# Reordering the ScalarE and VectorE work for the first units of the second feed-forward block

A Trainium2 kernel in raw Bass, reviewed for correctness before it was run.

## The reference

~~~python
import jax, jax.numpy as jnp
from jax import lax
import numpy as np
D_MODEL = 1024
BATCH = 1
SEQ = 512
DEPTH = 1
D_MIX = D_MODEL
GLA_WIDTH = D_MIX // 2
GLA_HEADS = 4
GLA_DV = GLA_WIDTH // GLA_HEADS
GLA_DK = GLA_DV // 2
GLA_KW = GLA_HEADS * GLA_DK
GLA_GATE_RANK = 16
GLA_TAU = 16.0
GLA_CHUNK = 64
ATT_WIDTH = D_MIX - GLA_WIDTH
ATT_HEADS = 8
ATT_HD = ATT_WIDTH // ATT_HEADS
ROT_DIM = ATT_HD // 4
ROPE_THETA = 500000.0
DILATED_PATTERNS = ((128, 1), (512, 4), (2048, 16))
ATT_BLOCK = 128
D_FF = 2816
EPS = 1e-6
IN_SIZES = (GLA_KW, GLA_KW, GLA_WIDTH, GLA_WIDTH, GLA_GATE_RANK, ATT_WIDTH, ATT_WIDTH, ATT_WIDTH)
D_IN = GLA_KW * 2 + GLA_WIDTH * 2 + GLA_GATE_RANK + ATT_WIDTH * 3
kernel_name = "hymba_gla_dilated_macaron_layer"
def rms_norm(x, g):
    xf = x.astype(jnp.float32)
    y = xf * lax.rsqrt(jnp.mean(xf * xf, axis=-1, keepdims=True) + EPS)
    return (y * g.astype(jnp.float32)).astype(x.dtype)
def swiglu(x, w1, w3, w2):
    return (jax.nn.silu(x @ w1) * (x @ w3)) @ w2
def rope_tables(positions):
    inv_freq = ROPE_THETA ** (-jnp.arange(0, ROT_DIM, 2, dtype=jnp.float32) / ROT_DIM)
    ang = positions.astype(jnp.float32)[..., None] * inv_freq
    return jnp.cos(ang)[:, :, None, :], jnp.sin(ang)[:, :, None, :]
def rope_partial(t, cos, sin):
    half = ROT_DIM // 2
    cos = cos.astype(t.dtype)
    sin = sin.astype(t.dtype)
    t1 = t[..., :half]
    t2 = t[..., half:ROT_DIM]
    return jnp.concatenate([t1 * cos - t2 * sin, t2 * cos + t1 * sin, t[..., ROT_DIM:]], axis=-1)
def gla_chunked(q, k, v, log_a):
    B, H, S, dk = q.shape
    dv = v.shape[-1]
    n = S // GLA_CHUNK
    def chunks(t):
        return t.astype(jnp.float32).reshape(B, H, n, GLA_CHUNK, t.shape[-1])
    q, k, v, g = chunks(q), chunks(k), chunks(v), chunks(log_a)
    b = jnp.cumsum(g, axis=3)
    b_last = b[:, :, :, -1:, :]
    q_dec = q * jnp.exp(b)
    k_inv = k * jnp.exp(-b)
    k_tail = k * jnp.exp(b_last - b)
    causal = jnp.tril(jnp.ones((GLA_CHUNK, GLA_CHUNK), dtype=bool))
    a = jnp.where(causal, jnp.einsum('bhnid,bhnjd->bhnij', q_dec, k_inv), 0.0)
    o_intra = jnp.einsum('bhnij,bhnje->bhnie', a, v)
    u = jnp.einsum('bhnjd,bhnje->bhnde', k_tail, v)
    decay = jnp.exp(b_last[:, :, :, 0, :])
    def step(state, inp):
        dec_c, u_c = inp
        return dec_c[..., None] * state + u_c, state
    init = jnp.zeros((B, H, dk, dv), jnp.float32)
    _, s_prev = lax.scan(step, init, (jnp.moveaxis(decay, 2, 0), jnp.moveaxis(u, 2, 0)))
    s_prev = jnp.moveaxis(s_prev, 0, 2)
    o_inter = jnp.einsum('bhnid,bhnde->bhnie', q_dec, s_prev)
    return (o_intra + o_inter).reshape(B, H, S, dv)
def dilated_branch(q, k, v, window, dilation):
    B, H, S, hd = q.shape
    L = S // dilation
    span = window // dilation
    nb = -(-L // ATT_BLOCK)
    Lp = nb * ATT_BLOCK
    def to_blocks(t):
        t = t.reshape(B, H, L, dilation, hd).transpose(0, 1, 3, 2, 4)
        t = jnp.pad(t, ((0, 0), (0, 0), (0, 0), (0, Lp - L), (0, 0)))
        return t.reshape(B, H, dilation, nb, ATT_BLOCK, hd)
    qb, kb, vb = to_blocks(q), to_blocks(k), to_blocks(v)
    shift = ((0, 0), (0, 0), (0, 0), (1, 0), (0, 0), (0, 0))
    kk = jnp.concatenate([jnp.pad(kb[:, :, :, :-1], shift), kb], axis=4)
    vv = jnp.concatenate([jnp.pad(vb[:, :, :, :-1], shift), vb], axis=4)
    s = jnp.einsum('bhrnqd,bhrnkd->bhrnqk', qb, kk).astype(jnp.float32)
    blk = jnp.arange(nb)[:, None, None]
    qi = jnp.arange(ATT_BLOCK)[None, :, None] + ATT_BLOCK
    ki = jnp.arange(2 * ATT_BLOCK)[None, None, :]
    dist = qi - ki
    mask = (dist >= 0) & (dist <= span) & (blk * ATT_BLOCK + ki - ATT_BLOCK >= 0)
    s = jnp.where(mask, s, -jnp.inf)
    m = jnp.max(s, axis=-1, keepdims=True)
    p = jnp.exp(s - m)
    den = jnp.sum(p, axis=-1, keepdims=True)
    o = jnp.einsum('bhrnqk,bhrnkd->bhrnqd', p.astype(v.dtype), vv).astype(jnp.float32) / den
    lse = (m + jnp.log(den))[..., 0]
    o = o.reshape(B, H, dilation, Lp, hd)[:, :, :, :L].transpose(0, 1, 3, 2, 4).reshape(B, H, S, hd)
    lse = lse.reshape(B, H, dilation, Lp)[:, :, :, :L].transpose(0, 1, 3, 2).reshape(B, H, S)
    return o, lse
def dilated_attention(q, k, v):
    outs, lses = [], []
    for window, dilation in DILATED_PATTERNS:
        o, lse = dilated_branch(q, k, v, window, dilation)
        outs.append(o)
        lses.append(lse)
    w = jax.nn.softmax(jnp.stack(lses, axis=0), axis=0)
    return jnp.sum(w[..., None] * jnp.stack(outs, axis=0), axis=0)
def setup_inputs(seed: int = 0) -> dict:
    key = jax.random.key(seed)
    ks = jax.random.split(key, 20)
    f32 = jnp.float32
    def nrm(k, shape, fan_in):
        return jax.random.normal(k, shape, f32) * (fan_in ** -0.5)
    def gain(k, shape):
        return 1.0 + 0.02 * jax.random.normal(k, shape, f32)
    x = jax.random.normal(ks[0], (BATCH, SEQ, D_MODEL), f32)
    positions = jnp.broadcast_to(jnp.arange(SEQ, dtype=jnp.int32)[None, :], (BATCH, SEQ))
    return {
        "x": x,
        "positions": positions,
        "ffn1_norm": gain(ks[1], (DEPTH, D_MODEL)),
        "ffn1_w1": nrm(ks[2], (DEPTH, D_MODEL, D_FF), D_MODEL),
        "ffn1_w3": nrm(ks[3], (DEPTH, D_MODEL, D_FF), D_MODEL),
        "ffn1_w2": nrm(ks[4], (DEPTH, D_FF, D_MODEL), D_FF),
        "mix_norm": gain(ks[5], (DEPTH, D_MODEL)),
        "w_in": nrm(ks[6], (DEPTH, D_MODEL, D_IN), D_MODEL),
        "gla_w_a2": nrm(ks[7], (DEPTH, GLA_GATE_RANK, GLA_KW), GLA_GATE_RANK),
        "gla_b_a": 0.01 * jax.random.normal(ks[8], (DEPTH, GLA_KW), f32),
        "gla_out_norm": gain(ks[9], (DEPTH, GLA_WIDTH)),
        "att_out_norm": gain(ks[10], (DEPTH, ATT_WIDTH)),
        "w_out": nrm(ks[11], (DEPTH, D_MIX, D_MODEL), D_MIX),
        "ffn2_norm": gain(ks[12], (DEPTH, D_MODEL)),
        "ffn2_w1": nrm(ks[13], (DEPTH, D_MODEL, D_FF), D_MODEL),
        "ffn2_w3": nrm(ks[14], (DEPTH, D_MODEL, D_FF), D_MODEL),
        "ffn2_w2": nrm(ks[15], (DEPTH, D_FF, D_MODEL), D_FF),
        "final_norm": gain(ks[16], (D_MODEL,)),
    }
def reference(x, positions, ffn1_norm, ffn1_w1, ffn1_w3, ffn1_w2, mix_norm, w_in, gla_w_a2, gla_b_a,
              gla_out_norm, att_out_norm, w_out, ffn2_norm, ffn2_w1, ffn2_w3, ffn2_w2, final_norm):
    B, S, _ = x.shape
    cos, sin = rope_tables(positions)
    offsets = []
    acc = 0
    for size in IN_SIZES[:-1]:
        acc += size
        offsets.append(acc)
    for l in range(DEPTH):
        x = x + 0.5 * swiglu(rms_norm(x, ffn1_norm[l]), ffn1_w1[l], ffn1_w3[l], ffn1_w2[l])
        h = rms_norm(x, mix_norm[l])
        proj = h @ w_in[l]
        gq, gk, gv, gr, ga, aq, ak, av = jnp.split(proj, offsets, axis=-1)
        def heads(t, nh):
            return t.reshape(B, S, nh, -1).transpose(0, 2, 1, 3)
        log_a = jax.nn.log_sigmoid((ga @ gla_w_a2[l] + gla_b_a[l]).astype(jnp.float32)) / GLA_TAU
        o_gla = gla_chunked(heads(gq, GLA_HEADS) * (GLA_DK ** -0.5), heads(gk, GLA_HEADS),
                            heads(gv, GLA_HEADS), heads(log_a, GLA_HEADS))
        o_gla = rms_norm(o_gla, gla_out_norm[l].reshape(GLA_HEADS, 1, GLA_DV))
        o_gla = o_gla.transpose(0, 2, 1, 3).reshape(B, S, GLA_WIDTH).astype(x.dtype) * jax.nn.silu(gr)
        q = rope_partial(aq.reshape(B, S, ATT_HEADS, ATT_HD), cos, sin) * (ATT_HD ** -0.5)
        k = rope_partial(ak.reshape(B, S, ATT_HEADS, ATT_HD), cos, sin)
        v = av.reshape(B, S, ATT_HEADS, ATT_HD)
        o_att = dilated_attention(q.transpose(0, 2, 1, 3), k.transpose(0, 2, 1, 3), v.transpose(0, 2, 1, 3))
        o_att = o_att.transpose(0, 2, 1, 3).reshape(B, S, ATT_WIDTH)
        o_att = rms_norm(o_att, att_out_norm[l]).astype(x.dtype)
        x = x + jnp.concatenate([o_gla, o_att], axis=-1) @ w_out[l]
        x = x + 0.5 * swiglu(rms_norm(x, ffn2_norm[l]), ffn2_w1[l], ffn2_w3[l], ffn2_w2[l])
    return rms_norm(x, final_norm)
_drawn_inputs = setup_inputs
def setup_inputs(seed=0):
    import zlib
    import numpy as np
    out = dict(_drawn_inputs(seed))
    spreads = {}
    factors = {'ffn1_norm': 4.655,
     'gla_b_a': 25.91,
     'gla_out_norm': 156.916,
     'att_out_norm': 87.273,
     'ffn2_norm': 25.359,
     'final_norm': 23.348}
    for name, (base, spread) in spreads.items():
        noise = np.random.default_rng([zlib.crc32(name.encode()), seed]).standard_normal(out[name].shape)
        drawn = base * np.exp(spread * noise) if base else spread * noise
        out[name] = __import__('jax').numpy.asarray(drawn.astype(out[name].dtype))
    for name, factor in factors.items():
        out[name] = (out[name] * factor).astype(out[name].dtype)
    return out
~~~

## The kernel before

This version passed the check below.

Parts that the change does not touch are left out, as marked.

~~~python
import math
from contextlib import ExitStack
import numpy as np
import concourse.bass as bass
from concourse import mybir
F32 = mybir.dt.float32
F32R = mybir.dt.float32r
I32 = mybir.dt.int32
U32 = mybir.dt.uint32
ALU = mybir.AluOpType
ACT = mybir.ActivationFunctionType
P = 128
D = 1024
S = 512
KC = D // P
ST = S // P
D_FF = 2816
FT = D_FF // P
PARTS = ((0, 12), (12, 22))
GLA_W, GLA_H, GLA_DV, GLA_DK, GLA_KW, GLA_RANK, CHUNK = 512, 4, 128, 64, 256, 16, 64
ATT_W, ATT_H, HD, ROT = 512, 8, 64, 16
NCH = S // CHUNK
EPS = 1e-6
THETA = 500000.0
PATTERNS = ((128, 1), (512, 4), (2048, 16))
GQ, GK, GV, GR, GA, AQ, AK, AV = 0, 256, 512, 1024, 1536, 1552, 2064, 2576
T_GQ, T_GK, T_GR, T_AQ, T_AK, T_GA = 0, 2, 4, 8, 9, 16
UP_W, A_W, V_W = 2 * D, 2 * D, 4 * S
FFN_UNITS = FT + 2 * KC
FFN_TILES = 2 * FT + 2 * KC
MIX_UNITS = 4 + 2 + 2 + 4 + 4
GA_COLS = 32
MIX_TILES = 1 + 16 + 8 + 8
BANK_CREDIT = 4
LAST_KC = PARTS[1][1] - PARTS[1][0]
LAST_UNITS, STAIR = LAST_KC // 2, 4
WARM = 9
FIRST_SQUARES = 3
SEVEN = {(0, 0): (5, 6, 7, 8, 9, 10, 11), (0, 12): tuple(range(10)), (2, 0): tuple(range(3, 12)),
         (2, 12): tuple(range(10))}
TOKEN_SUMS = {0: {1: (1,), 2: (2, 3)}, 2: {0: (2, 3)}}
PAIRS = KC // 2
QUAD = 4 * P
B22_AT, B21_AT, B11_AT, B12_AT = 0, QUAD, 2 * QUAD, 3 * QUAD
UP_AT = {(0, 0): B11_AT, (0, 1): B12_AT, (1, 0): B21_AT, (1, 1): B22_AT}
G_FFN1, G_MIX, G_FFN2, G_FINAL, G_GLA, G_ATT, G_BA = 0, 8, 16, 24, 32, 36, 40
N_GAINS = 42
C_ID, C_ONE, C_FREQ, C_SGN, C_EPS = 0, 128, 256, 257, 258
N_CONST = 259
M_STRIP, M_TRI, M_SCAN = 0, 512, 1024
N_MASKS = 1536
ATT_TILES = ((0, 1), (2,), (3,))
PER_PAIR = len(ATT_TILES)
ATT_STEPS = PER_PAIR * ATT_H // 2
HALF = S // 2
PROB_BUFS = 3
MOVES = 16
MOVES_BEFORE = {2: range(0, 5), 3: range(5, 11), 4: range(11, MOVES)}
SHARED_FROM = 8
NORM = {0: 0, 2: 2}
OUT_BANKS = (0, 1, 4, 5, 2, 3, 6, 7)
OUT_GROUP = 4
TILE_STEPS = (0, 1, 2, 4, 5, 7)
HEAD_STEPS = (0, 0, 1, 1, 2, 3, 4, 4, 5, 6)
PART_STEPS = (7, 8, 10, 11, 12, 13, 13, 14)
MAGIC = 1.5 * 2.0 ** 23
TWO_PI = (6.28125, 0.00193500518798828125, 2 * math.pi - 6.28125 - 0.00193500518798828125)
SCORE_SCALE = HD ** -0.5
FAR = -1e30
def layer_program(nc, xw_dram, positions, gains_in, up1, down1, w_proj, w_ga, w_v, w_a2, w_o, up2, down2,
                  const_in, masks_in, final_gain, out):
    ctx = ExitStack()
    with ctx:
        def sb(name, shape, dt=F32, scope=ctx):
            return scope.enter_context(nc.sbuf_tensor(name, shape, dt))
        def sem(name):
            return ctx.enter_context(nc.semaphore(name))
# ... lines 78 to 180 left out
        ps = [ctx.enter_context(nc.psum_tensor(f"bank{b}", [P, S], F32)) for b in range(8)]
# ... lines 182 to 218 left out
        att_sq_split = sem("att_sq_split")
        tile_done = sem("tile_done")
        tile_out = sem("tile_out")
        v_half = sem("v_half")
# ... lines 223 to 313 left out
        U_LAST = 2 * FFN_UNITS + MIX_UNITS - KC
        N_UNITS = U_LAST + LAST_UNITS
        T_LAST = 2 * FFN_TILES + MIX_TILES - KC
# ... lines 317 to 335 left out
        def in_tokens(layer, kind, a):
            return layer == 2 and kind == "down" and a > 0
        def ffn_phases(u0, t0):
            out = []
            for a, b in PARTS:
                out.append(("up", u0, t0, b - a, a))
                u0, t0 = u0 + b - a, t0 + 2 * (b - a)
                out.append(("down", u0, t0, KC, a))
                u0, t0 = u0 + KC, t0 + KC
            return out
        def hidden(phase):
# ... lines 347 to 464 left out
        def _(act):
            def split(u, i, size):
                act.wait_ge(w_in[u % 2], 16 * (u // 2 + 1) + 16 * i)
                nc.scalar.activation(w_hi[slot_of(u)][:, 0:size], raw[u % 2][:, 0:size], ACT.Copy).then_inc(w_round, 1)
            def round_raw(u, side):
                act.wait_ge(w_in[u % 2], 16 * (u // 2 + 1))
                hi = w_hi[(first_half[u] + side) % 2]
# ... lines 472 to 474 left out
                else:
                    nc.scalar.activation(hi[:, 0:QUAD], raw[u % 2][:, B22_AT:B22_AT + QUAD], ACT.Copy)
            def round_sums(u, side):
                act.wait_ge(w_sums, 4 * sevens.index(u) + 4)
                hi = w_hi[(first_half[u] + side) % 2]
# ... lines 480 to 482 left out
            def round_half(m):
                u, side = halves[m]
                if u in sevens:
                    round_raw(u, side)
                    round_sums(u, side)
                else:
                    split(u, 0, unit_size(u))
            def split_next(u, i, tiles):
                if isinstance(i, int):
                    u, i = u + 2 * i, 0
                    if split_count(u) + 1 < len(halves):
                        act.wait_ge(tile_done, tiles)
                        round_half(split_count(u) + 1)
                else:
                    act.wait_ge(tile_done, tiles)
                    split(u + 2, i, unit_size(u + 2))
            def round_h(layer, m, col):
# ... lines 500 to 514 left out
            def move_blocks(n):
# ... lines 516 to 521 left out
                ).then_inc(x_moved, 16)
            def scale_pair(layer, p):
                done, gain = PAIRS * (layer // 2) + p, G_FFN2 if layer else G_FFN1
                if p:
# ... lines 526 to 532 left out
                ins.then_inc(h_scaled, 1)
            def round_pair(layer, p):
                act.wait_ge(sums_step, 3 * (PAIRS * (layer // 2) + p) + 3)
                nc.scalar.activation(tok_sums[1 + layer // 2][:, p, 0, :, :], spare(4, 8), ACT.Copy).then_inc(sums_round, 1)
            def ffn(layer, base, tbase, g_hi, gate, prod, next_gain):
                gb = FT * (layer // 2)
                for kind, u0, t0, n, a in ffn_phases(base, tbase):
                    def silu(f):
                        if u0 + f in sevens:
                            act.wait_ge(gate_scaled, sevens.index(u0 + f) + 1)
                        else:
                            act.wait_ge(tile_out, BANK_CREDIT + t0 + 2 * f + 1)
                        nc.scalar.activation(gate[:], gate[:], ACT.Silu).then_inc(silu_done, 1)
                    def round_g(f):
                        if u0 + f in sevens:
                            act.wait_ge(up_half, 2 * sevens.index(u0 + f) + 2)
                        act.wait_ge(tile_out, BANK_CREDIT + t0 + 2 * f + 2)
                        nc.scalar.activation(g_hi[:, f, :], prod[:], ACT.Copy).then_inc(g_round, 1)
                    def snap(f, term):
                        s, bank = sevens.index(u0 + f), 2 * (f % 2)
                        act.wait_ge(term_done, 4 * s + term + 1)
                        if term == 0 and s >= 2:
                            act.wait_ge(gate_scaled, s - 1)
                        if term == 0 and layer == 0 and a:
                            act.wait_ge(ang_sin, 2)
                        if term == 1 and s:
                            act.wait_ge(up_half, 2 * s - 1)
                        where = (ps[bank + 1][:, 0:HALF], ps[bank][:, HALF:S], ps[bank + 1][:, 0:HALF],
                                 ps[bank + 1][:, 0:HALF])[term]
                        to = (snap_gate[s % 2][:, 0:HALF], snap_up[:, 0:HALF], snap_gate[s % 2][:, HALF:S],
                              snap_up[:, HALF:S])[term]
                        nc.scalar.activation(to, where, ACT.Copy).then_inc(snap_taken, 1)
                    def up_phase():
                        made = TOKEN_SUMS[layer] if a == 0 else {}
                        for f in range(n + 1):
                            seven = f < n and u0 + f in sevens
                            pairs, coming = made.get(f - 1, ()), made.get(f, ())
                            if u0 == 0 and f == 2:
                                silu(0)
                                split_next(1, 0, t0 + 4)
                                round_pair(0, 0)
                                round_g(0)
                            elif u0 == 0 and f == 1:
                                scale_pair(0, coming[0])
                                continue
                            turning = seven and f and u0 + f - 1 not in sevens
                            if f:
                                if not turning and (u0 + f - 1 not in sevens or f == n):
                                    silu(f - 1)
                                if f == n:
                                    round_g(f - 1)
                                if not (u0 == 0 and f == 2):
                                    split_next(u0 + f - 1, 0, t0 + 2 * f)
                            if seven:
                                snap(f, 0)
                            if turning or f and u0 + f - 1 in sevens and f < n:
                                silu(f - 1)
                            if seven:
                                snap(f, 1)
                                snap(f, 2)
                            if f:
                                if pairs:
                                    round_pair(layer, pairs[0])
                                if f < n:
                                    round_g(f - 1)
                                for p in pairs[1:]:
                                    scale_pair(layer, p)
                                    round_pair(layer, p)
                            if coming:
                                scale_pair(layer, coming[0])
                            if seven:
                                v, side = halves[first_half[u0 + f] + 2]
                                act.wait_ge(seven_half, sevens.index(u0 + f) + 1)
                                if v in sevens:
                                    round_raw(v, side)
                                    snap(f, 3)
                                    round_sums(v, side)
                                else:
                                    split(v, 0, unit_size(v))
                                    snap(f, 3)
                    def down(i, j):
                        m = 2 * i + j
                        if a:
                            act.wait_ge(tile_out, BANK_CREDIT + t0 + m + 1)
                            if layer == 0:
                                round_h(1, m, next_gain)
                            square_x(layer + 1, m)
                            if layer == 0 and isinstance(i, int) and m == KC - 1:
                                round_squares(1)
                        split_next(u0 + j, i, t0 + m + 1)
                    if in_tokens(layer, kind, a):
                        continue
                    if kind == "up":
                        if a == 0:
                            n_sum = NORM[layer]
                            round_squares(n_sum)
                            if layer:
                                split_next(u0 - 1, 0, t0)
                                round_pair(layer, 0)
                                scale_pair(layer, 1)
                            else:
                                scale_pair(0, 0)
                            act.wait_ge(sums_done, n_sum + 1)
                            nc.scalar.activation(rstd[:], ps[6][:], ACT.Ln, bias=const[:, C_EPS:C_EPS + 1],
                                                 scale=1.0 / D).then_inc(sums_out, 1)
                            act.wait_ge(sums_out, n_sum + 1)
                            nc.scalar.activation(rstd[:], rstd[:], ACT.Exp, scale=-0.5).then_inc(rstd_done, 1)
                            if layer:
                                round_pair(layer, 1)
                        up_phase()
                        continue
                    with act.Fori(0, n // 2 - 1) as i:
                        for j in range(2):
                            down(i, j)
                    for j in range(2):
                        if j and layer == 0 and a:
                            nc.scalar.activation(wa2_hi[:], wa2[:], ACT.Copy).then_inc(wa2_round, 1)
                        down(n // 2 - 1, j)
            act.dma_start(gains[:].rearrange("p n a -> p (n a)"), gains_in).then_inc(gains_in_sem, 16)
            for m in range(KC):
                act.wait_ge(xw_in[m] if m < KC - 1 else w_in[0], 16)
                nc.scalar.activation(w_hi[0][:, first_cols(m)], x[:, m, S:S + 2 * P],
                                     ACT.Copy).then_inc(first_round if m < KC - 1 else w_round, 1)
                if m == 0:
                    act.wait_ge(gains_in_sem, 16)
                round_h(0, m, G_FFN1)
            def square_first(m):
                nc.scalar.activation(first_squares[m], x[:, m, 0:S], ACT.Square).then_inc(first_sq, 1)
            for m in range(FIRST_SQUARES):
                square_first(m)
            split(1, 0, unit_size(1))
            for m in range(FIRST_SQUARES, KC):
                square_first(m)
            split_next(0, 0, 2)
# ... lines 667 to 671 left out
            nc.scalar.activation(rope_c[:], rope_c[:], ACT.Sin).then_inc(rope_tab, 1)
            act.wait_ge(tile_done, T_MIX + 2)
            nc.scalar.activation(gate_in[:, 0, :], ps[4][:], ACT.Copy).then_inc(gate_round, 1)
            root(1)
            U, T = U_MIX - 1, T_MIX
# ... lines 677 to 714 left out
            def move_tile(n, w):
                t = T + 17 + 2 * n + w
                act.wait_ge(tile_done, t + 1)
                act.wait_ge(tile_out, BANK_CREDIT + t)
                nc.scalar.activation(projT[:, T_AQ + 2 * n + w, :], ps[w][:], ACT.Copy).then_inc(tile_out, 1)
# ... lines 720 to 742 left out
            def round_quarter(u, q, tiles):
                cols = slice(q * S, q * S + S)
                if q == 0:
                    act.wait_ge(tile_done, tiles)
                    act.wait_ge(w_in[u % 2], 16 * (u // 2 + 1))
                nc.scalar.activation(w_hi[slot_of(u)][:, cols], raw[u % 2][:, cols],
# ... lines 749 to 805 left out
            UO, TO = U + 13, T + 25
# ... lines 807 to 817 left out
            for m in range(6):
# ... lines 819 to 822 left out
                square_x(2, m)
            scale_pair(2, 0)
            act.wait_ge(tile_out, BANK_CREDIT + TO + 7)
            square_x(2, 6)
# ... lines 827 to 862 left out
        def _(dve):
# ... lines 864 to 938 left out
            def reciprocal_root(root, n, out):
                dve.wait_ge(root_done, root)
                nc.vector.reciprocal(out, out).then_inc(rstd_done, 1)
                dve.wait_ge(rstd_done, n + 1)
            def sum_pair(layer, p):
                made = 3 * (PAIRS * (layer // 2) + p)
                dve.wait_ge(h_scaled, PAIRS * (layer // 2) + p + 1)
                if p:
                    dve.wait_ge(sums_ready, made // 3)
                b12 = spare(1, 2)
                nc.vector.tensor_tensor(spare(4, 7, 2), spare(0, 4, 3), b12.broadcast_to([P, 2, HALF]),
                                        ALU.subtract).then_inc(sums_step, 1)
                dve.wait_ge(sums_step, made + 1)
                nc.vector.scalar_tensor_tensor(spare(5, 6), spare(4, 5), -1.0, spare(3, 4),
                                               ALU.mult, ALU.subtract).then_inc(sums_step, 1)
                dve.wait_ge(sums_step, made + 2)
                nc.vector.scalar_tensor_tensor(spare(7, 8), spare(5, 6), -1.0, spare(2, 3),
                                               ALU.mult, ALU.subtract).then_inc(sums_step, 1)
            def low_pair(layer, p):
                sums = tok_sums[1 + layer // 2]
                dve.wait_ge(sums_round, PAIRS * (layer // 2) + p + 1)
                nc.vector.tensor_tensor(sums[:, p, 1, :, :], spare(4, 8), sums[:, p, 0, :, :].bitcast(F32),
                                        ALU.subtract).then_inc(sums_ready, 1)
            def ffn(layer, base, tbase, g_hi, g_lo, gate, prod, next_gain):
                gb = FT * (layer // 2)
                for kind, u0, t0, n, a in ffn_phases(base, tbase):
                    if in_tokens(layer, kind, a):
                        continue
                    def gate_of_eight(f):
                        t, bank = t0 + 2 * f, 4 if u0 + f == 0 else 2 * (f % 2)
                        dve.wait_ge(tile_done, t + 1)
                        nc.vector.tensor_tensor(gate[:], ps[bank][:], rstd[:], ALU.mult).then_inc(tile_out, 1)
                    def product_of_eight(f):
                        t, bank = t0 + 2 * f, 4 if u0 + f == 0 else 2 * (f % 2)
                        dve.wait_ge(tile_done, t + 2)
                        dve.wait_ge(silu_done, gb + a + f + 1)
                        nc.vector.tensor_tensor(prod[:], ps[bank + 1][:], gate[:], ALU.mult).then_inc(tile_out, 1)
                    def gate_of_seven(f):
                        s, t, bank = sevens.index(u0 + f), t0 + 2 * f, 2 * (f % 2)
                        dve.wait_ge(tile_done, t + 1)
                        dve.wait_ge(snap_taken, 4 * s + 3)
                        nc.vector.tensor_tensor(gate[:], ps[bank][:], snap_gate[s % 2], ALU.add).then_inc(tile_out, 1)
                        dve.wait_ge(tile_out, BANK_CREDIT + t + 1)
                        nc.vector.tensor_tensor(gate[:], gate[:], rstd[:], ALU.mult).then_inc(gate_scaled, 1)
                        dve.wait_ge(snap_taken, 4 * s + 4)
                        nc.vector.tensor_tensor(prod[:, HALF:S], snap_up[:, 0:HALF], snap_up[:, HALF:S],
                                                ALU.add).then_inc(up_half, 1)
                    def product_of_seven(f):
                        s, t, bank = sevens.index(u0 + f), t0 + 2 * f, 2 * (f % 2)
                        dve.wait_ge(silu_done, gb + a + f + 1)
                        dve.wait_ge(up_half, 2 * s + 1)
                        nc.vector.scalar_tensor_tensor(prod[:, HALF:S], prod[:, HALF:S], -1.0, gate[:, HALF:S],
                                                       ALU.mult, ALU.mult).then_inc(up_half, 1)
                        dve.wait_ge(tile_done, t + 2)
                        nc.vector.scalar_tensor_tensor(prod[:, 0:HALF], ps[bank + 1][:, 0:HALF], -1.0, gate[:, 0:HALF],
                                                       ALU.mult, ALU.mult).then_inc(tile_out, 1)
                    def low_g(f):
                        dve.wait_ge(g_round, gb + a + f + 1)
                        nc.vector.tensor_tensor(g_lo[:, f, :], prod[:], g_hi[:, f, :].bitcast(F32),
                                                ALU.subtract).then_inc(g_ready, 1)
                        dve.wait_ge(g_ready, gb + a + f + 1)
                    def up_phase():
                        made = TOKEN_SUMS[layer] if a == 0 else {}
                        for f in range(n + 1):
                            seven = f < n and u0 + f in sevens
                            pairs = made.get(f - 1, ())
                            summed = False
                            if f:
                                if u0 + f - 1 in sevens:
                                    gate_of_seven(f - 1)
                                    if f < n:
                                        split_next(u0 + f - 1, 0)
                                    product_of_seven(f - 1)
                                else:
                                    gate_of_eight(f - 1)
                                    if layer and a == 0 and f == 1:
                                        low_pair(layer, 1)
                                    if pairs:
                                        sum_pair(layer, pairs[0])
                                    product_of_eight(f - 1)
                                    if u0 + f - 1 == 0:
                                        split_next(1, 0)
                                    elif u0 + f - 1 != 1:
                                        split_next(u0 + f - 1, 0)
                                if u0 == 0 and f == PARTS[0][1] - 3:
                                    dve.wait_ge(pool_step, 2)
                                if u0 + f == 1:
                                    low_pair(0, 0)
                                if pairs:
                                    low_pair(layer, pairs[0])
                                if seven:
                                    v, side = halves[first_half[u0 + f] + 2]
                                    summed = v in sevens and side == 0
                                    if summed:
                                        add_blocks(v)
                                low_g(f - 1)
                                if f == n:
                                    split_next(u0 + f - 1, 0)
                                for p in pairs[1:]:
                                    sum_pair(layer, p)
                                    low_pair(layer, p)
                            if seven:
                                m = first_half[u0 + f] + 2
# ... lines 1042 to 1045 left out
                    def down(i, j):
                        m = 2 * i + j
                        dve.wait_ge(tile_done, t0 + m + 1)
                        dve.wait_ge(tile_out, BANK_CREDIT + t0 + m)
                        nc.vector.tensor_tensor(prod[:], ps[4 + j][:], rstd[:], ALU.mult).then_inc(down_scaled, 1)
                        dve.wait_ge(down_scaled, scaled_before + m + 1)
                        nc.vector.scalar_tensor_tensor(x[:, m, 0:S], prod[:], 0.5, x[:, m, 0:S],
                                                       ALU.mult, ALU.add).then_inc(tile_out, 1)
                        if a:
                            if layer == 0:
                                low_h(8 + m, m, next_gain)
                            add_square(layer + 1, m)
                            if layer == 0 and isinstance(i, int) and m == KC - 1:
                                low_squares(1)
                        split_next(u0 + j, i)
                    scaled_before = KC * layer + (KC if a else 0)
                    if kind == "up":
                        if a == 0:
                            if layer:
                                low_squares(NORM[layer])
                            sum_pair(layer, 0)
                            if layer:
                                split_next(u0 - 1, 0)
                                low_pair(layer, 0)
                                sum_pair(layer, 1)
                            dve.wait_ge(rstd_done, NORM[layer] + 1)
                            clear_sums()
                        up_phase()
                        continue
                    with dve.Fori(0, n // 2 - 1) as i:
                        for j in range(2):
                            down(i, j)
                    for j in range(2):
                        if j and layer == 0 and a:
                            dve.wait_ge(ga_in, 16)
                            nc.vector.tensor_tensor(w_gate[:], raw_ga[:],
                                                    gains[:, G_MIX:G_MIX + KC, :].broadcast_to([P, KC, GA_COLS]),
                                                    ALU.mult).then_inc(ga_scaled, 1)
                            dve.wait_ge(wa2_round, 1)
                            nc.vector.tensor_tensor(wa2_lo[:], wa2[:], wa2_hi[:].bitcast(F32),
                                                    ALU.subtract).then_inc(wa2_split, 1)
                        down(n // 2 - 1, j)
            nc.vector.memset(credit[:], 0.0).then_inc(tile_out, BANK_CREDIT)
            nc.vector.memset(rope_c[:, 0:P], 0.0).then_inc(warm_zero, 1)
            for m in range(KC):
                if m < KC - 1:
                    dve.wait_ge(first_round, m + 1)
                else:
                    dve.wait_ge(w_round, 1)
                nc.vector.tensor_tensor(w_lo[0][:, first_cols(m)], x[:, m, S:S + 2 * P],
                                        w_hi[0][:, first_cols(m)].bitcast(F32),
                                        ALU.subtract).then_inc(first_split if m < KC - 1 else w_split, 1)
# ... lines 1098 to 1118 left out
            U, T = U_MIX - 1, T_MIX
            def query_tile(w, t):
                dve.wait_ge(tile_done, t + 1)
                nc.vector.tensor_tensor(projT[:, T_GQ + w, :], ps[w][:], rstd[:], ALU.mult).then_inc(tile_out, 1)
            query_tile(0, T)
# ... lines 1124 to 1126 left out
            def project(unit, tile, t):
                for w in range(2):
                    dve.wait_ge(tile_done, t + w + 1)
                    nc.vector.tensor_tensor(projT[:, tile + w, :], ps[2 * ((unit + 1) % 2) + w][:], rstd[:],
                                            ALU.mult).then_inc(tile_out, 1)
            def values_out(values, banks, t0):
                dve.wait_ge(tok_diag, 1)
                for t in range(ST):
                    dve.wait_ge(tile_done, t0 + t + 1)
                    nc.vector.tensor_scalar(values[:, t, :], ps[banks[t]][:], rstd_tok[:, t:t + 1], None,
                                            ALU.mult).then_inc(tile_out, 1)
# ... lines 1138 to 1266 left out
            def add_tokens(t, half):
                cols = slice(half * S, half * S + S)
                dve.wait_ge(tile_done, T_LAST + 2 * t + half + 1)
                dve.wait_ge(x_moved, 16 * MOVES)
                nc.vector.scalar_tensor_tensor(x_tok[:, t, cols], last_bank(t, half)[:], rstd_tok[:, t:t + 1], x_tok[:, t, cols],
# ... lines 1272 to 1358 left out
            for t in range(ST):
                dve.wait_ge(tile_done, T + 13 + t + 1)
                nc.vector.tensor_scalar(x[:, 2 * t:2 * t + 2, S:S + 2 * P],
                                        ps[(2, 3, 0, 1)[t]][:].rearrange("p (a f) -> p a f", a=2),
# ... lines 1363 to 1403 left out
            UO, TO = U + 13, T + 25
# ... lines 1405 to 1413 left out
            for m in range(KC):
                if m == KC - 1:
                    low_h(16 + 6, 6, G_FFN2)
                dve.wait_ge(tile_done, TO + m + 1)
                nc.vector.tensor_tensor(x[:, m, 0:S], x[:, m, 0:S], ps[OUT_BANKS[m]][:], ALU.add).then_inc(tile_out, 1)
                if m == OUT_GROUP - 1:
# ... lines 1420 to 1437 left out
        def _(pe):
# ... lines 1439 to 1442 left out
            def tile_of(slot, w, bank, order=range(KC), wait=None, base=0, hidden_g=None, col_of=proj_col):
                m_hi, m_lo = hidden_g or (h_hi, h_lo)
                for pos, k in enumerate(order):
# ... lines 1446 to 1448 left out
                    last = product(ps[bank][:], w_hi[slot][:, col:col + P], w_lo[slot][:, col:col + P],
                                   m_hi[:, k, :], m_lo[:, k, :], pos == 0, pos == len(order) - 1)
                last.then_inc(tile_done, 1)
            def channel_sums(n, bank):
                pe.wait_ge(ones_rounded, 1)
# ... lines 1454 to 1457 left out
            def ffn(layer, base, tbase, g_hi, g_lo, gate, prod):
                gb, sums = FT * (layer // 2), tok_sums[1 + layer // 2]
                for kind, u0, t0, n, a in ffn_phases(base, tbase):
                    if in_tokens(layer, kind, a):
                        continue
                    def eight(f):
                        first = layer and a == 0 and f == 0
                        pe.wait_ge(w_split, split_count(u0 + f))
                        for w in range(2):
                            t = t0 + 2 * f + w
                            if not u0 + f == 2:
                                pe.wait_ge(tile_out, t + BANK_CREDIT - 3)
                            tile_of(slot_of(u0 + f), w, 2 * (f % 2) + w, wait=h_ready if first and w == 0 else None,
                                    base=8 * layer, col_of=up_col)
                            if first and w == 1:
                                pe.wait_ge(sq_added, 9 * layer)
                                pe.wait_ge(tile_out, BANK_CREDIT + t0)
                                channel_sums(NORM[layer], 6)
                    def seven(f):
                        s, t, m = sevens.index(u0 + f), t0 + 2 * f, first_half[u0 + f]
                        gates, ups = ps[2 * (f % 2)], ps[2 * (f % 2) + 1]
                        left, right = slice(0, HALF), slice(HALF, S)
# ... lines 1480 to 1506 left out
                        term(ups[:, left], 1, QUAD, summed(2)).then_inc(term_done, 1)
                        term(gates[:, right], 1, 2 * QUAD, block(1, right)).then_inc(tile_done, 1)
                        pe.wait_ge(snap_taken, 4 * s + 4)
                        term(ups[:, left], 1, 0, summed(3)).then_inc(tile_done, 1)
                    def first_unit():
                        def weights_ready(k, own, whole):
# ... lines 1513 to 1516 left out
                        for k in range(KC):
# ... lines 1518 to 1525 left out
                            for w in range(2):
# ... lines 1527 to 1531 left out
                                if k == KC - 1:
                                    last.then_inc(tile_done, 1)
                    def late_low(slot, w, bank, rounded, split):
                        rounded()
# ... lines 1536 to 1542 left out
                        for k in range(KC):
                            col = up_col(w, k)
                            last = nc.tensor.matmul(ps[bank][:], w_lo[slot][:, col:col + P], h_hi[:, k, :],
                                                    start=False, stop=k == KC - 1)
                        last.then_inc(tile_done, 1)
                    def second_unit():
                        late_low(1, 0, 2, lambda: pe.wait_ge(w_round, 2), lambda: pe.wait_ge(w_split, 2))
                        for k in range(KC):
# ... lines 1551 to 1553 left out
                            if k == KC // 2 - 1:
                                channel_sums(0, 6)
                        last.then_inc(tile_done, 1)
                    def down(i, j, first=False):
                        t = t0 + 2 * i + j
                        pe.wait_ge(w_split, first_half[u0 + j] + 1 + 2 * i)
                        pe.wait_ge(tile_out, t + BANK_CREDIT - 1)
# ... lines 1561 to 1583 left out
            for k in range(KC):
                g = k % 4
                last = nc.tensor.matmul(ps[4][GA_COLS * g:GA_COLS * (g + 1), :], w_gate[:, k, :], x[:, k, 0:S],
                                        start=k < 4, stop=k >= 4)
            last.then_inc(tile_done, 1)
            pe.wait_ge(sq_added, 9)
            channel_sums(1, 6)
            U, T = U_MIX - 1, T_MIX
# ... lines 1592 to 1597 left out
            def project_values(unit, half, banks, free):
                slot = slot_of(U + unit)
                pe.wait_ge(w_split, split_count(U + unit))
                for t in range(ST):
# ... lines 1602 to 1609 left out
                    if half:
                        last.then_inc(tile_done, 1)
                if half == 0:
                    last.then_inc(v_half, 1)
# ... lines 1614 to 1661 left out
            def project_heads(n, w, half, chunks=None):
# ... lines 1663 to 1671 left out
                if KC - 1 in chunks:
                    last.then_inc(tile_done, 1)
            pe.wait_ge(tile_out, BANK_CREDIT + T + 1)
            for p in range(2):
# ... lines 1676 to 1777 left out
            UO, TO = U + 13, T + 25
# ... lines 1779 to 1804 left out
            def heads_part(m, p):
# ... lines 1806 to 1812 left out
                if p == 3:
                    ins.then_inc(tile_done, 1)
            for k in range(ATT_STEPS + 3):
                if k < ATT_STEPS:
# ... lines 1817 to 1870 left out
            for t in range(ST):
                for half in range(2):
                    for k in range(LAST_KC - (2 if t < 2 else 4), LAST_KC):
                        ins = last_product(t, half, k)
                    ins.then_inc(tile_done, 1)
def _constants():
    c = np.zeros((P, N_CONST), np.float32)
# ... lines 1878 to 1885 left out
    masks[:, M_TRI:M_TRI + S] = np.tile(tri, (1, ST))
# ... lines 1887 to 1896 left out
def kernel(x, positions, ffn1_norm, ffn1_w1, ffn1_w3, ffn1_w2, mix_norm, w_in, gla_w_a2, gla_b_a, gla_out_norm,
# ... lines 1898 to 1923 left out
    arrays = {
# ... lines 1925 to 1934 left out
        "w_a2": np.tile(np.pad(np.asarray(gla_w_a2)[0], ((0, GA_COLS - GLA_RANK), (0, 0))), (P // GA_COLS, 1)),
# ... lines 1936 to 1942 left out
    ap = {k: nc.dram_tensor("in_" + k, v.shape, mybir.dt.from_np(v.dtype), kind="ExternalInput").ap() for k, v in arrays.items()}
    out = nc.dram_tensor("out", (ST, P, D), F32, kind="ExternalOutput").ap()
# ... lines 1945 to 1950 left out
~~~

## The change

The opening of the second FFN's first up phase is written out by hand rather than driven by the generic loop. ScalarE and VectorE split unit `u0 + 2` earlier. They also interleave token-sum pairs 1 to 3 with the gates and products of units 0 and 1, so that TensorE reaches the seven-product units sooner. `up_phase` then resumes at `SECOND_FROM = 3`, and `TOKEN_SUMS` keeps only the first layer's schedule.

~~~diff
--- before.py
+++ after.py
@@ -37,9 +37,10 @@
 WARM = 9
 FIRST_SQUARES = 3
 SEVEN = {(0, 0): (5, 6, 7, 8, 9, 10, 11), (0, 12): tuple(range(10)), (2, 0): tuple(range(3, 12)),
          (2, 12): tuple(range(10))}
-TOKEN_SUMS = {0: {1: (1,), 2: (2, 3)}, 2: {0: (2, 3)}}
+TOKEN_SUMS = {1: (1,), 2: (2, 3)}
+SECOND_FROM = 3
 PAIRS = KC // 2
 QUAD = 4 * P
 B22_AT, B21_AT, B11_AT, B12_AT = 0, QUAD, 2 * QUAD, 3 * QUAD
 UP_AT = {(0, 0): B11_AT, (0, 1): B12_AT, (1, 0): B21_AT, (1, 1): B22_AT}
@@ -562,10 +563,10 @@
                         to = (snap_gate[s % 2][:, 0:HALF], snap_up[:, 0:HALF], snap_gate[s % 2][:, HALF:S],
                               snap_up[:, HALF:S])[term]
                         nc.scalar.activation(to, where, ACT.Copy).then_inc(snap_taken, 1)
                     def up_phase():
-                        made = TOKEN_SUMS[layer] if a == 0 else {}
-                        for f in range(n + 1):
+                        made = TOKEN_SUMS if layer == a == 0 else {}
+                        for f in range(SECOND_FROM if layer and a == 0 else 0, n + 1):
                             seven = f < n and u0 + f in sevens
                             pairs, coming = made.get(f - 1, ()), made.get(f, ())
                             if u0 == 0 and f == 2:
                                 silu(0)
@@ -637,9 +638,21 @@
                                                  scale=1.0 / D).then_inc(sums_out, 1)
                             act.wait_ge(sums_out, n_sum + 1)
                             nc.scalar.activation(rstd[:], rstd[:], ACT.Exp, scale=-0.5).then_inc(rstd_done, 1)
                             if layer:
+                                split_next(u0, 0, t0 + 2)
                                 round_pair(layer, 1)
+                                scale_pair(layer, 2)
+                                silu(0)
+                                round_pair(layer, 2)
+                                round_g(0)
+                                scale_pair(layer, 3)
+                                silu(1)
+                                round_pair(layer, 3)
+                                act.wait_ge(tile_done, t0 + 4)
+                                round_raw(u0 + 3, 0)
+                                round_g(1)
+                                round_sums(u0 + 3, 0)
                         up_phase()
                         continue
                     with act.Fori(0, n // 2 - 1) as i:
                         for j in range(2):
@@ -997,10 +1010,10 @@
                         nc.vector.tensor_tensor(g_lo[:, f, :], prod[:], g_hi[:, f, :].bitcast(F32),
                                                 ALU.subtract).then_inc(g_ready, 1)
                         dve.wait_ge(g_ready, gb + a + f + 1)
                     def up_phase():
-                        made = TOKEN_SUMS[layer] if a == 0 else {}
-                        for f in range(n + 1):
+                        made = TOKEN_SUMS if layer == a == 0 else {}
+                        for f in range(SECOND_FROM if layer and a == 0 else 0, n + 1):
                             seven = f < n and u0 + f in sevens
                             pairs = made.get(f - 1, ())
                             summed = False
                             if f:
@@ -1010,10 +1023,8 @@
                                         split_next(u0 + f - 1, 0)
                                     product_of_seven(f - 1)
                                 else:
                                     gate_of_eight(f - 1)
-                                    if layer and a == 0 and f == 1:
-                                        low_pair(layer, 1)
                                     if pairs:
                                         sum_pair(layer, pairs[0])
                                     product_of_eight(f - 1)
                                     if u0 + f - 1 == 0:
@@ -1069,8 +1080,22 @@
                                 low_pair(layer, 0)
                                 sum_pair(layer, 1)
                             dve.wait_ge(rstd_done, NORM[layer] + 1)
                             clear_sums()
+                            if layer:
+                                gate_of_eight(0)
+                                split_next(u0, 0)
+                                low_pair(layer, 1)
+                                sum_pair(layer, 2)
+                                product_of_eight(0)
+                                gate_of_eight(1)
+                                low_pair(layer, 2)
+                                low_g(0)
+                                sum_pair(layer, 3)
+                                product_of_eight(1)
+                                low_pair(layer, 3)
+                                split_next(u0 + 1, 0)
+                                low_g(1)
                         up_phase()
                         continue
                     with dve.Fori(0, n // 2 - 1) as i:
                         for j in range(2):
~~~

## The check

The check is the build for the chip, then a run in the instruction-level simulator with its race detector on. The run must end, and the outputs must be finite and agree with the reference within bounds. The ways it can end:

A. it passes
B. a data race: two accesses to the same memory (SBUF, PSUM or DRAM) that nothing orders, a PSUM bank conflict among them
C. a semaphore race: a wait that different increments can meet, or an increment or clear that is not ordered with a wait and can change what the wait sees
D. deadlock or hang: instructions wait on each other for ever, whether the build finds the cycle, the simulator stops, or the run times out
E. NaN or inf turns up in an output or on the way
F. wrong values: finite, but they differ from the reference by more than the check allows
G. a read of memory that was never written or still holds another tile's data, or an access out of bounds
H. the build refuses the kernel: no space, an operand or instruction that the hardware rules do not allow, or a check of the builder such as low-precision accumulation
I. the chip stops the program with an error

## The review, before the run

**Coverage of the loop.** For layer 2 with `a == 0`, the old trips f = 0, 1 and 2 did the following:
- pairs 2 and 3, and `low_pair(layer, 1)`;
- gate, product, silu, `round_g` and `low_g` of units 0 and 1;
- `split_next` for `u0` and `u0 + 1`.

Each appears exactly once in the new preamble. `layer == a == 0` leaves layer 0's schedule as it was, and parts with `a > 0` still start at 0.

**Split indices.** The half after next from `u0 + 1` is side 0 of `u0 + 3`, the first seven-product unit of `(2, 0)`. So `round_raw(u0 + 3, 0)` plus `round_sums(u0 + 3, 0)` equals the old `split_next(u0 + 1, 0, t0 + 4)`. The hand-written `act.wait_ge(tile_done, t0 + 4)` protects the `w_hi` slot that unit `u0 + 1` used. Safe.

**Counts.** `tile_out` still rises in the order gate 0, product 0, gate 1, product 1. PE's `t + BANK_CREDIT - 3` therefore still names the right evacuation: tile `t0+4` needs gate 0 and `t0+5` needs product 0. `sums_step`, `sums_ready`, `g_round` and `g_ready` keep their order. Safe.

**Deadlock.**
- ScalarE runs split `u0+2`, round 1, scale 2, silu 0, round 2, `round_g(0)`, scale 3, silu 1, round 3, `round_raw`, `round_g(1)`, `round_sums`.
- VectorE runs gate 0, split, low 1, sum 2, product 0, gate 1, low 2, `low_g(0)`, sum 3, product 1, low 3, split, `low_g(1)`.
- Silu 1 needs gate 1, which needs only `tile_done >= t0+3`. Round 3 needs sum 3, which needs scale 3 and low 2. `round_g(1)` needs product 1, and VectorE issues that before the split that waits on `round_sums`.
- PE can finish unit `u0+1` with the credits in hand. No cycle is found.

**`spare` and `tok_sums`.** `sum_pair` waits `sums_ready`, and `low_pair` waits `sums_round`. `low_pair(layer, 3)` still precedes the split of `u0+3`'s first half. Safe.

**`prod`.** Product 1 overwrites it after `low_g(0)`. That call waits `g_round` for ScalarE's read and ends with `dve.wait_ge(g_ready, gb + a + f + 1)` for its own read. Safe.

**`gate`, the least trusted place.** There is one `gate` buffer. `product_of_eight(0)` reads it in `nc.vector.tensor_tensor(prod[:], ps[bank + 1][:], gate[:], ALU.mult)` and signals `tile_out = BANK_CREDIT + t0 + 2`. The next VectorE call is now `gate_of_eight(1)`, which writes all of `gate[:]`. Its only wait is `tile_done >= t0 + 3`.

PE's tile `t0+2` waited only for `tile_out >= BANK_CREDIT + t0 - 1`. So that wait says nothing about product 0 having finished. No semaphore orders the read before the overwrite.

The old order had `low_g(0)` between them. It waits `g_round`, which `round_g(0)` raises only after `tile_out >= BANK_CREDIT + t0 + 2`, so product 0 was known complete. The move to before `low_g(0)` drops that edge.

Both instructions are on VectorE, so the question is whether queue order suffices. In these places the code never relies on it for a write after a read:
- `low_g` ends by waiting on its own `g_ready` before `prod` is reused;
- `sum_pair` waits on VectorE's own `sums_ready` before rewriting `spare(4, 8)`;
- `down` waits `tile_out >= BANK_CREDIT + t0 + m` before rewriting `prod`.

Those waits have no other visible purpose. That suggests the detector wants a semaphore between same-engine instructions that touch the same bytes. If queue order is accepted for a later write, the kernel passes. The values would be right in either case.

**Numerics, shapes, build.** The operations, operands and rounding are unchanged, and there is no new allocation.

A 0.36, B 0.54, C 0.02, D 0.04, E 0.005, F 0.015, G 0.01, H 0.005, I 0.005

Forecast: B

## The result

The version failed with a data race.

~~~text
RaceCondition: Single-core race (core 0)
WRITE(gate2) without proper synchronization with prior op READ(gate2) which is DVE instruction #642, but this WRITE is only synchronized with DVE instructions through #640.
Prior Instruction I-3471 : DVE TensorTensor wait:S[silu_done]>=23 out=[dt.float32@prod2_set:[[512, 128], [1, 512]]] in=[dt.float32@bank1_set:[[512, 128], [1, 512]], dt.float32@gate2_set:[[512, 128], [1, 512]]] op=AluOpType.mult  update:S[tile_out]++1
Current Instruction I-3473 : DVE TensorTensor wait:S[tile_done]>=96 out=[dt.float32@gate2_set:[[512, 128], [1, 512]]] in=[dt.float32@bank2_set:[[512, 128], [1, 512]], dt.float32@rstd_set:[[512, 128], [1, 512]]] op=AluOpType.mult  update:S[tile_out]++1
~~~

## The repair

A later version passed the same check. Against the failing version:

~~~diff
--- before.py
+++ after.py
@@ -1081,18 +1081,19 @@
                                 sum_pair(layer, 1)
                             dve.wait_ge(rstd_done, NORM[layer] + 1)
                             clear_sums()
                             if layer:
                                 gate_of_eight(0)
                                 split_next(u0, 0)
                                 low_pair(layer, 1)
                                 sum_pair(layer, 2)
                                 product_of_eight(0)
+                                dve.wait_ge(tile_out, BANK_CREDIT + t0 + 2)
                                 gate_of_eight(1)
                                 low_pair(layer, 2)
                                 low_g(0)
                                 sum_pair(layer, 3)
                                 product_of_eight(1)
                                 low_pair(layer, 3)
                                 split_next(u0 + 1, 0)
                                 low_g(1)
                         up_phase()
~~~

## Why

**The fault.** The new VectorE preamble for layer 2 calls these two in a row:

`product_of_eight(0)`
`gate_of_eight(1)`

The first reads the single `gate` buffer in `nc.vector.tensor_tensor(prod[:], ps[bank + 1][:], gate[:], ALU.mult)`. The second overwrites it in `nc.vector.tensor_tensor(gate[:], ps[bank][:], rstd[:], ALU.mult)`. Nothing between them waits for the first to complete.

**Matching the message.** The numbers pick out this pair.
- In layer 2, `gb` is `FT * (layer // 2)` = 22. So `product_of_eight(0)` waits `silu_done` ≥ 22 + 0 + 0 + 1 = 23, as printed for the prior instruction, which reads `bank1` and `gate2`.
- The first layer-2 tile is `t0` = FFN_TILES + MIX_TILES = 60 + 33 = 93. So `gate_of_eight(1)` waits `tile_done` ≥ 93 + 2 + 1 = 96, as printed for the current instruction, which reads `bank2` and writes `gate2`.

**Why the write's own wait does not help.** `tile_done` ≥ 96 says that TensorE finished tile `t0 + 2`. TensorE began that tile after `pe.wait_ge(tile_out, t + BANK_CREDIT - 3)`, which is 95 + 4 − 3 = 96. Gate 0 raises `tile_out` to 98 and product 0 raises it to 99. In `eight(0)` TensorE had also waited `pe.wait_ge(tile_out, BANK_CREDIT + t0)`, which is 97, before `channel_sums`. Neither 96 nor 97 carries news of product 0.

The message says VectorE is synchronized only through #640, while the read is #642. That fits the last self-wait before it, `dve.wait_ge(sums_step, made + 2)` in `sum_pair(layer, 2)`. That wait covers the pair's second instruction, with the third as #641. The tool prints no list that confirms this numbering.

**Why the earlier version passed.** In its loop, `low_g(0)` ran in trip f = 1, before `gate_of_eight(1)` in trip f = 2. `low_g(0)` waits `g_round`. ScalarE raises that in `round_g(0)` only after `act.wait_ge(tile_out, BANK_CREDIT + t0 + 2 * f + 2)`, which is 99. Product 0 was therefore known complete before `gate` was rewritten. The change moved `gate_of_eight(1)` ahead of `low_g(0)` and lost this indirect edge.

**The repair.** Its only line is `dve.wait_ge(tile_out, BANK_CREDIT + t0 + 2)`, placed before `gate_of_eight(1)`. It waits for 99, the value that product 0's own increment brings. The later version passed, so the line is enough for this check.

It is a true ordering edge and not a way round the detector: the overwrite cannot start before the read has completed. It cannot deadlock, since the instruction it waits for stands earlier in the same queue. The rest of the reordering stays as it was, so none of it was at fault under this check. The second gate-to-product pair needs no such line: `low_g(1)` follows `product_of_eight(1)` and waits on `round_g(1)`.

Moving `gate_of_eight(1)` back behind `low_g(0)` should restore the old edge too; not run.

**Not settled.** No run shows whether the failing version computes right values with the detector off.

## On a chip

No harm on a chip is shown. The PSUM page of the Trainium skill calls VectorE's queue strict FIFO, and the Vector engine page measures stale data only for a same-engine read after a write without a semaphore; a write after a read, as here, is not measured, so the fault may be only the checker's objection.

## The review in hindsight

The forecast was B, and the cause named was the one reported. The deciding step was taking the wait in front of the overwrite and working out what it proves: "PE's tile `t0+2` waited only for `tile_out >= BANK_CREDIT + t0 - 1`. So that wait says nothing about product 0 having finished." It then found the lost edge: "The move to before `low_g(0)` drops that edge."

Whether queue order would be accepted was left open, and the review leaned towards B from the kernel's habits: self-waits on `g_ready`, `sums_ready` and `tile_out`. The tool's message bears that reading out, though the review's "never relies on it" speaks only for the places it lists. Its "waited only" passes over the wait for `BANK_CREDIT + t0` in `eight(0)`, which is also short of product 0, so the conclusion stands.

Another sentence also claims more than was shown: "The values would be right in either case." Nothing printed measures a write after a read on VectorE without a wait.

## What to carry to other kernels

When calls on one engine are reordered, list every buffer that a moved call overwrites, find its last reader on each engine, and name the semaphore wait or explicit drain that proves that reader complete, even when both run on the same engine. Such an edge can be indirect, through another engine's handshake in a call that stood between them, as `low_g` did here. Work out which value of the reader's semaphore the overwrite's waits guarantee and compare it with the value the reader's increment produces. Here the detector did not accept VectorE's queue order as that proof.
